# A change to a kernel

A Trainium2 kernel in Tile. Each change is traced through the code before it is run; then its result is given, and at the end why.

## The inputs

From the reference program:

~~~python
D_MODEL = 1024
BATCH = 1
SEQ = 1024
DEPTH = 1
GRID_W = 64
CTX_LEN = 256
GLA_HEADS = 4
GLA_DK = D_MODEL // 2
GLA_DV = D_MODEL
GLA_HK = GLA_DK // GLA_HEADS
GLA_HV = GLA_DV // GLA_HEADS
GLA_RANK = 16
GLA_GATE_NORM = 16.0
GLA_CHUNK = 64
CONV_CH = D_MODEL
CONV_K = 3
N_EXPERTS = 16
EC_CAPACITY = 2
D_EXPERT = 2 * D_MODEL
N_MOD = 6
EPS = 1e-6
P_IN = 2 * GLA_DK + 2 * GLA_DV + 2 * GLA_RANK + 3 * CONV_CH + 2 * D_MODEL
kernel_name = "hybrid_gla_shortconv_ecmoe_dit"
_drawn_inputs = setup_inputs
def setup_inputs(seed: int = 0) -> dict:
    key = jax.random.key(seed)
    ks = jax.random.split(key, 21)
    D = D_MODEL
    def nrm(k, shape, s):
        return jax.random.normal(k, shape, jnp.float32) * s
    return {
        "x": nrm(ks[0], (BATCH, SEQ, D), 1.0),
        "c": nrm(ks[1], (BATCH, D), 1.0),
        "ctx": nrm(ks[2], (BATCH, CTX_LEN, D), 1.0),
        "c_ctx": nrm(ks[3], (D,), 1.0),
        "w_ada": nrm(ks[4], (DEPTH, D, N_MOD * D), 0.5 * D ** -0.5),
        "b_ada": nrm(ks[5], (DEPTH, N_MOD * D), 0.01),
        "norm1_g": 1.0 + nrm(ks[6], (DEPTH, D), 0.05),
        "norm2_g": 1.0 + nrm(ks[7], (DEPTH, D), 0.05),
        "w_in": nrm(ks[8], (DEPTH, D, P_IN), D ** -0.5),
        "gla_w_a_up": nrm(ks[9], (DEPTH, 2, GLA_RANK, GLA_DK), GLA_RANK ** -0.5),
        "gla_b_a": nrm(ks[10], (DEPTH, 2, GLA_DK), 0.1),
        "gla_norm_g": 1.0 + nrm(ks[11], (DEPTH, GLA_HV), 0.05),
        "gla_w_o": nrm(ks[12], (DEPTH, GLA_DV, D), GLA_DV ** -0.5),
        "conv_w": nrm(ks[13], (DEPTH, CONV_K, CONV_CH), CONV_K ** -0.5),
        "conv_w_out": nrm(ks[14], (DEPTH, CONV_CH, D), CONV_CH ** -0.5),
        "merge_w_out": nrm(ks[15], (DEPTH, D, D), D ** -0.5),
        "router_w": nrm(ks[16], (DEPTH, D, N_EXPERTS), D ** -0.5),
        "exp_w_gate": nrm(ks[17], (DEPTH, N_EXPERTS, D, D_EXPERT), D ** -0.5),
        "exp_w_up": nrm(ks[18], (DEPTH, N_EXPERTS, D, D_EXPERT), D ** -0.5),
        "exp_w_down": nrm(ks[19], (DEPTH, N_EXPERTS, D_EXPERT, D), D_EXPERT ** -0.5),
        "final_g": 1.0 + nrm(ks[20], (D,), 0.05),
    }
def setup_inputs(seed=0):
    import zlib
    import numpy as np
    out = dict(_drawn_inputs(seed))
    spreads = {}
    factors = {'ctx': 5.584,
     'c_ctx': 8.0,
     'b_ada': 5.036,
     'norm2_g': 4.853,
     'gla_w_a_up': 2.853,
     'gla_b_a': 8.0,
     'gla_norm_g': 8.0}
    for name, (base, spread) in spreads.items():
        noise = np.random.default_rng([zlib.crc32(name.encode()), seed]).standard_normal(out[name].shape)
        drawn = base * np.exp(spread * noise) if base else spread * noise
        out[name] = __import__('jax').numpy.asarray(drawn.astype(out[name].dtype))
    for name, factor in factors.items():
        out[name] = (out[name] * factor).astype(out[name].dtype)
    return out
~~~

## The kernel

This version passes the check below. Parts that the changes do not touch are left out, as marked.

~~~python
from contextlib import ExitStack
import concourse.bass as bass
import concourse.tile as tile
from concourse import mybir
from concourse.masks import make_identity
from concourse._compat import with_exitstack
F32 = mybir.dt.float32
F32R = mybir.dt.float32r
I32 = mybir.dt.int32
U32 = mybir.dt.uint32
U8 = mybir.dt.uint8
BF16 = mybir.dt.bfloat16
AF = mybir.ActivationFunctionType
OP = mybir.AluOpType
AX = mybir.AxisListType
D = 1024
N = 1024
NCTX = 256
KT = 8
H = 4
DK = 128
DV = 256
C = 128
# ... lines 24 to 28 left out
O_Q, O_K, O_V, O_G, O_LR, O_U, O_BG, O_CG, O_RG, O_RC = 0, 512, 1024, 2048, 3072, 3104, 4128, 5152, 6176, 7200
@with_exitstack
def block_kernel(ctx: ExitStack, tc, x, c, cx, c_ctx, w_ada, b_ada, norm1_g, norm2_g, w_in, w_a_up, b_a,
# ... lines 32 to 34 left out
    V, S, G, T = nc.vector, nc.scalar, nc.gpsimd, nc.tensor
    x, cx, out = x[0], cx[0], out[0]
    w_ada, w_in, w_a_up, gla_w_o = w_ada[0], w_in[0], w_a_up[0], gla_w_o[0]
# ... lines 38 to 44 left out
    dram = ctx.enter_context(tc.tile_pool(name="dram", bufs=1, space=bass.MemoryType.DRAM))
    psum = ctx.enter_context(tc.tile_pool(name="psum", bufs=8, space=bass.MemoryType.PSUM))
    const = ctx.enter_context(tc.tile_pool(name="const", bufs=1))
# ... lines 48 to 58 left out
    def ps(name="ps"):
        return psum.tile([128, 512], F32, name=name, tag="ps")
# ... lines 61 to 63 left out
    def mm3(p, a, b, first, last):
        T.matmul(p, a[0], b[0], start=first, stop=False)
        T.matmul(p, a[0], b[1], start=False, stop=False)
        T.matmul(p, a[1], b[0], start=False, stop=last)
    def products(p, ab, w, first, last, again=False):
        seq = [q for a, b in ab for q in ((a[0], b[0]), (a[0], b[1]) if w == 0 else (a[1], b[0]))]
        seq += [(a[1], b[0]) if w == 0 else (a[0], b[1]) for a, b in ab]
        for i, (a, b) in enumerate(seq):
            T.matmul(p, a, b, start=first and i == 0, stop=last and i == len(seq) - 1, skip_group_check=again)
# ... lines 73 to 76 left out
    def drain(gen, n=None):
        i = 0
        while n is None or i < n:
            try:
                next(gen)
            except StopIteration:
                return True
            i += 1
        return False
    class Stream:
        def __init__(self, units, load, halve, ahead_load, ahead_split):
            self.u, self.load, self.halve = units, load, halve
            self.al, self.asp = ahead_load, ahead_split
            self.limit = len(units)
            self.nl = self.ns = self.nu = 0
            self.raw, self.out = {}, {}
        def fill(self, n=None):
            while self.nl < min(self.limit, self.ns + (n or (self.al(self.ns) if callable(self.al) else self.al))):
                self.raw[self.nl] = self.load(self.u[self.nl])
                self.nl += 1
        def get(self, ahead=None):
            i = self.nu
            self.nu += 1
            want = min(self.limit, i + 1 + (self.asp if ahead is None else ahead))
            while self.ns < want:
                self.fill()
                self.out[self.ns] = self.halve(self.u[self.ns], self.raw.pop(self.ns))
# ... lines 104 to 106 left out
    WRAW, WHL = 3, 3
    def w_load(u):
        src, nk, cols, scale = u
        raw = wts.tile([128, 1024], F32, name="wraw", tag="wraw", bufs=WRAW)
        nc.sync.dma_start(raw.rearrange("p (k c) -> p k c", k=nk), src.rearrange("(k p) c -> p k c", p=128))
        return raw
    def w_halve(u, raw):
        src, nk, cols, scale = u
        if scale == "merge":
            hi, lo = X("mwh"), X("mwl")
            return raw
        hi = wts.tile([128, 1024], F32R, name="whi", tag="whi", bufs=WHL)
        lo = wts.tile([128, 1024], F32R, name="wlo", tag="wlo", bufs=WHL)
        if scale == "dve":
            V.tensor_copy(hi, raw)
            V.tensor_sub(lo, raw, hi.bitcast(F32))
        elif scale is None:
            split(hi, lo, raw)
        else:
            for k in range(nk):
                q = slice(k * cols, (k + 1) * cols)
                S.activation(hi[:, q], raw[:, q], AF.Copy, scale=scale(k))
                V.scalar_tensor_tensor(lo[:, q], raw[:, q], scale(k), hi[:, q].bitcast(F32),
                                       op0=OP.mult, op1=OP.subtract)
        return lambda k: (hi[:, k * cols:(k + 1) * cols], lo[:, k * cols:(k + 1) * cols])
    units = []
    def uz(src, scale=None):
        units.append((src, 8, 128, scale))
    def um(src):
        units.append((src[0:512], 4, 256, None))
        units.append((src[512:1024], 4, 256, None))
    for k in range(KT):
        units.append((w_in[k * 128:(k + 1) * 128, O_V:O_V + 1024], 1, 1024, None))
    for h in range(H):
        uz(w_in[:, O_K + h * DK:O_K + (h + 1) * DK])
    for h in range(H):
# ... lines 143 to 145 left out
        for j in range(4):
            b_ = O_RG if h < 2 else O_RC
            j = 4 * (h % 2) + j
            uz(w_in[:, b_ + j * 128:b_ + (j + 1) * 128])
    for j in range(2):
        uz(w_in[:, O_U + j * 128:O_U + (j + 1) * 128])
    BASE = len(units)
    for j in range(8):
        uz(conv_w_out[:, j * 128:(j + 1) * 128])
    for f in range(2):
        for j in range(8):
            uz(gla_w_o[:, j * 128:(j + 1) * 128], lambda k: vcol("gn", k % 2))
    ws = Stream(units, w_load, w_halve, WRAW, 1)
    ws.limit = BASE
    def get_m():
        a, b = ws.get(2), ws.get(2)
# ... lines 162 to 164 left out
    def rstd_of(dst, ssq, n, cols, eng=None):
# ... lines 166 to 169 left out
        eng.tensor_scalar(a, ssq, 1.0 / n, EPS, op0=OP.mult, op1=OP.add)
# ... lines 171 to 173 left out
        eng.tensor_scalar(t, t, -0.5, 1.5, op0=OP.mult, op1=OP.add)
# ... lines 175 to 177 left out
    ones = const.tile([128, 128], F32, name="ones")
    V.memset(ones, 1.0)
# ... lines 180 to 189 left out
    for nm, ap in (("c", c.rearrange("a (r q) -> (a r) q", q=128)), ("cctx", c_ctx.rearrange("(r q) -> r q", q=128)),
                   ("b_ada", b_ada[:, :2 * D].rearrange("a (r q) -> (a r) q", q=128)),
                   ("g1", norm1_g.rearrange("a (r q) -> (a r) q", q=128)),
                   ("g2", norm2_g.rearrange("a (r q) -> (a r) q", q=128)),
                   ("conv", conv_w.rearrange("a w (r q) -> (a w r) q", q=128)),
# ... lines 195 to 201 left out
    T.transpose(vps[:, :128], vrow, ident)
    vec = const.tile([128, 128], F32, name="vec")
    V.tensor_copy(vec, vps[:, :128])
    def vcol(nm, i=0, n=1):
        return vec[:, VO[nm] + i:VO[nm] + i + n]
    cS = const.tile([128, 2, KT], F32, name="cS")
    sg_ = small.tile([128, 2 * KT], F32, name="sg_")
    S.activation(sg_, vec[:, 0:16], AF.Exp, scale=-1.0)
    V.tensor_scalar(sg_, sg_, 1.0, None, op0=OP.add)
    V.reciprocal(sg_, sg_)
    V.tensor_mul(cS.rearrange("p a b -> p (a b)"), sg_, vec[:, 0:16])
    gp, gpool = open_pool("gp", "right")
    gpool.tile([128, 56], F32, name="pad")
    hp, gw = open_pool("gw", "right")
    hpool = gw
    GB = 15
# ... lines 218 to 224 stand in the diff
        return xt
    def load_rows(src, t0, n):
        return [load_into(q4("xt"), src, t0 + t) for t in range(n)]
    def norm_rows(xs):
        for xt in xs:
            sq = gw.tile([128, D], BF16, name="sq", tag="g2", bufs=4)
            ssq = small.tile([128, 1], F32, name="ssq_h", tag="ssq_h")
            S.activation(sq, xt, AF.Square, accum_out=ssq)
            rs = small.tile([128, 1], F32, name="rs_h", tag="rs_h")
            rstd_of(rs, ssq, D, 1)
            V.tensor_scalar(xt, xt, rs, None, op0=OP.mult)
    def transposed(xs, k, p, o):
        for t, xt in enumerate(xs):
            T.transpose(p[:, o + t * 128:o + (t + 1) * 128], xt[:, k * 128:(k + 1) * 128], ident)
    def modulated(p, k, cond, hi, lo):
        w = hi.shape[1]
        y = g2("yt")
        g, b = G1[:, k, cond:cond + 1], mod[:, k, cond:cond + 1]
        if k % 2:
            V.tensor_scalar(y[:, :w], p, g, b, op0=OP.mult, op1=OP.add)
# ... lines 245 to 250 stand in the diff
        j = len(pairs)
        t = X("adaw", F32)
        t3 = t.rearrange("p (k c) -> p k c", k=8)
        for b in range(2):
            nc.sync.dma_start(t3[:, :, b * 128:(b + 1) * 128],
                              w_ada[:, b * D + j * 128:b * D + (j + 1) * 128].rearrange("(k p) c -> p k c", p=128))
        pairs.append(t3)
    load_pair()
    lrraw = hpool.tile([128, KT, 32], F32, name="lrraw")
    nc.sync.dma_start(lrraw, w_in[:, O_LR:O_LR + 32].rearrange("(k p) c -> p k c", p=128))
    ws.fill(1)
    load_pair()
    ws.fill(2)
# ... lines 264 to 268 left out
    smask = gpool.tile([128, N + 1], BF16, name="smask")
    G.memset(smask, 1.0)
    G.memset(smask[:, 0:N + 1:C], 0.0)
# ... lines 272 to 275 left out
    G1 = const.tile([128, KT, 2], F32, name="G1")
    cS32 = hpool.tile([128, KT, 32], F32, name="cS32")
    G.memset(cS32, 0.0)
    V.tensor_copy(cS32[:, :, 0:2], cS.rearrange("p a k -> p k a"))
    def ada_mm(j):
        p = ps()
        for k in range(KT):
            q = 32 * (k % 4)
            T.matmul(p[q:q + 32, :256], cS32[:, k], pairs[j][:, k], start=(k < 4), stop=(k >= 4))
        a = hpool.tile([128, 256], F32, name="ada", tag="ada", bufs=2)
        V.tensor_copy(a, p[:, :256])
        return a
    def ada_cols(j, a):
        p = ps()
        for b in range(2):
            T.transpose(p[:, b * 128:(b + 1) * 128], a[:, b * 128:(b + 1) * 128], ident)
        t = small.tile([128, 2, 2], F32, name="adat", tag="adat")
        V.tensor_reduce(t, p[:, :256].rearrange("p (b q c) -> p b c q", b=2, q=4)[:, :, 0:2, :], axis=AX.X, op=OP.add)
        V.tensor_tensor(mod[:, j:16:8, :], t, vec[:, VO["b_ada"] + j:VO["b_ada"] + 16:8, None].to_broadcast([128, 2, 2]),
                        op=OP.add)
        V.tensor_scalar(G1[:, j, :], mod[:, 8 + j, :], 1.0, vcol("g1", j), op0=OP.add, op1=OP.mult)
    def split_lr():
        for t, eng in ((lrh, 0), (lrl, 1)):
            t4 = t.rearrange("p (k a c) -> p k a c", k=8, a=4)
            if eng == 0:
                for k in range(KT):
                    S.copy(t4[:, k], lrraw[:, k, None, :].to_broadcast([128, 4, 32]))
            else:
                h4 = lrh.rearrange("p (k a c) -> p k a c", k=8, a=4)
                for k in range(KT):
                    V.tensor_tensor(t4[:, k], lrraw[:, k, None, :].to_broadcast([128, 4, 32]), h4[:, k].bitcast(F32),
                                    op=OP.subtract)
    hcX = [(q4("hch", F32R), q4("hcl", F32R)) for g in range(2)]
    hcT = [tuple(a[:, (k % 4) * 256:(k % 4 + 1) * 256] for a in hcX[k // 4]) for k in range(KT)]
    def ctx_in(k):
        p = ps()
        transposed(xc, k, p, 0)
        modulated(p[:, :NCTX], k, 1, *hcT[k])
# ... lines 314 to 328 left out
    for j in range(KT):
        if j + 2 < KT:
# ... lines 331 to 333 left out
        if j in (5, 6):
            xl2.append(load_into(war if j == 5 else wah.bitcast(F32), x, j - 1))
        if j >= 4:
            norm_rows(xl[j - 4:j - 3])
        if j + 1 < KT:
            a = ada_mm(j + 1)
        w = ws.get()
        for t in range(2):
            st = (hcT[j][0][:, t * 128:(t + 1) * 128], hcT[j][1][:, t * 128:(t + 1) * 128])
            for hf in range(2):
                wh, wl = w(0)
                mm3(pv[t][hf], st, (wh[:, hf * 512:(hf + 1) * 512], wl[:, hf * 512:(hf + 1) * 512]), j == 0, j == KT - 1)
            if t == 0 and j + 1 < KT:
                ada_cols(j + 1, a)
        mm3(plr[:, :NCTX], (lrh[:, j * 128:(j + 1) * 128], lrl[:, j * 128:(j + 1) * 128]), hcT[j], j == 0, j == KT - 1)
        if j + 1 < KT:
            ctx_in(j + 1)
    def lr_out(p, w, dst):
        S.copy(dst[0:32], p[0:32, :w])
        S.copy(dst[64:96], p[64:96, :w])
        th = g2("lr_t", F32R)
        S.copy(th[32:64, :w], p[32:64, :w])
        V.tensor_sub(dst[32:64], p[32:64, :w], th[32:64, :w].bitcast(F32))
    def low_rank(src, w, dst):
        p = ps()
        for k in range(KT):
            mm3(p[:, :w], (lrh[:, k * 128:(k + 1) * 128], lrl[:, k * 128:(k + 1) * 128]), src(k), k == 0, k == KT - 1)
        lr_out(p, w, dst)
    def decay_mm(lr, d, h, p):
        T.matmul(p, wa[:, d, h * 128:(h + 1) * 128], lr, start=True, stop=True)
    def decay_in(a, m, p, d, h):
        bcol = vcol("b_a", 4 * d + h)
        S.activation(a, p, AF.Abs, bias=bcol)
        V.tensor_scalar(m, p, bcol, 0.0, op0=OP.add, op1=OP.min)
    def after(e):
        o1 = small.tile([128, 1], F32, name="o1", tag="o1")
        V.tensor_scalar(o1, e[:, 0:1], 0.0, 1.0, op0=OP.mult, op1=OP.add)
        return o1
    def scan(out, m, mk, d):
        if d == 0:
            V.tensor_tensor_scan(out, mk, m, 0.0, op0=OP.mult, op1=OP.add)
        else:
            V.tensor_tensor_scan(out[:, ::-1], mk[:, ::-1], m[:, ::-1], 0.0, op0=OP.mult, op1=OP.add)
    lrc = hpool.tile([96, NCTX], F32R, name="lrc")
    SCX = gpool.tile([128, 2, H, DV], F32, name="SCX")
    one_n = ones[:, 0:1].to_broadcast([128, NCTX])
    ea = xl[2:4]
    ema = SCX.rearrange("p d h e -> p d (h e)")
    def ctx_decay():
# ... lines 383 to 393 left out
        for d in range(2):
            S.activation(ea[d], ea[d], AF.Exp, scale=-1.0)
# ... lines 396 to 404 left out
        for d in range(2):
# ... lines 406 to 408 left out
            for h in range(H):
                q = slice(h * 256, (h + 1) * 256)
                S.activation(ea[d][:, q], ea[d][:, q], AF.Exp, scale=-1.0 / 16, bias=bl[:, h:h + 1])
# ... lines 412 to 421 left out
    for t in range(2):
        xl2.append(load_into(xc[t], x, 6 + t))
    hT = [None] * 8
    hX = [(X(f"hTh{q}"), X(f"hTl{q}")) for q in range(4)]
    def hs(k, a, b):
        o = (k % 2) * 1024
        return hX[k // 2][0][:, o + a:o + b], hX[k // 2][1][:, o + a:o + b]
    def latent_half(xs, f):
# ... lines 430 to 436 stand in the diff
    for h in range(H):
        wk = ws.get()
        if h % 2 == 0:
            pks.append(ps())
        pk = pks[h // 2][:, (h % 2) * 256:(h % 2 + 1) * 256]
        for k in range(KT):
            mm3(pk, wk(k), hcT[k], k == 0, k == KT - 1)
        drain(lh, 2)
        norm_rows(xl2[h:h + 1])
    vcx.append(value_out(1, xl[1]))
    def ctx_states():
        for h in range(H):
            pt = ps()
            for d in range(2):
                for t in range(2):
                    T.transpose(pt[:, (2 * d + t) * 128:(2 * d + t + 1) * 128],
                                ea[d][:, h * 256 + t * 128:h * 256 + (t + 1) * 128], ident)
            kd = g2("kdc")
# ... lines 455 to 457 left out
            for d in range(2):
                for t in range(2):
                    T.matmul(pu[:, d * 256:(d + 1) * 256], kd[:, (2 * d + t) * 128:(2 * d + t + 1) * 128], vcx[t][:, h * DV:(h + 1) * DV],
# ... lines 461 to 463 left out
    lrx = gpool.tile([96, N], F32R, name="lrx")
# ... lines 465 to 467 left out
    low_rank(lambda k: hs(k, 0, 512), 512, lrx[:, 0:512])
    drain(cd, 1)
    drain(lh, 2)
    def tokens(p, w, t2):
        for b in range(2):
            t = 2 * t2 + b
            for g in range(2):
                mmw(p[:, b * 256:(b + 1) * 256], [(hs(k, t * 128, (t + 1) * 128), w(k)) for k in range(4 * g, 4 * g + 4)],
                    1, g == 0, g == 1)
    def value_block(wv, vt, t2):
        p = ps()
        tokens(p, wv, t2)
        S.copy(vt[t2 // 2][:, (t2 % 2) * 512:(t2 % 2 + 1) * 512], p)
# ... lines 481 to 487 left out
    low_rank(lambda k: hs(k, 512, 1024), 512, lrx[:, 512:1024])
    drain(cd)
    og_d = dram.tile([8, 128, N], F32, name="og_d")
    sig_d = dram.tile([2, 8, 128, N], F32, name="sig_d")
    MID, LAST = (C // 2 - 1, C // 2), (C - 1, 0)
    def head_decay(h, E, RC, S0):
        am, pp = [], []
        for d in range(2):
# ... lines 496 to 500 left out
            am.append((a, m))
        for d in range(2):
            S.activation(am[d][0], am[d][0], AF.Exp, scale=-1.0)
        o1 = after(am[1][0])
        yield
        for d in range(2):
# ... lines 507 to 509 left out
            scan(a, m, smask[:, d:N + d], d)
            b3 = a.rearrange("p (c s) -> p c s", s=C)
            mid, last = b3[:, :, MID[d]], b3[:, :, LAST[d]]
# ... lines 513 to 521 left out
            V.tensor_tensor(m3, b3, mid[:, :, None].to_broadcast([128, NCH, C]), op=OP.subtract)
            RC.append(r)
            yield
        for d in range(2):
            a, m = am[d]
            r = RC[d]
            S.activation(r, r, AF.Exp, scale=1.0 / 16)
            S.activation(a, m, AF.Exp, scale=1.0 / 16)
            S.activation(m, m, AF.Exp, scale=-1.0 / 16)
            E.append((a, m))
        yield
    def head_start(h, RC, S0):
        for d in range(2):
            r = RC[d]
            s0 = gw.tile([128, DV], F32, name="s0", tag="sf" if d == 0 else "s0b", bufs=4 if d == 0 else 1)
            V.tensor_scalar(s0, SCX[:, d, h, :], r[:, NCH:], None, op0=OP.mult)
            S0.append(s0)
    def head_core(h, E, RC, S0, vtile, o, ssq):
        qin, kin = [E[0][0], E[1][0]], [E[0][1], E[1][1]]
        def decay_keys(d):
            kd = g4("kd")
            c0 = 0 if d == 0 else 1
            kd3, ki3 = kd.rearrange("p (c s) -> p c s", s=C), kin[d].rearrange("p (c s) -> p c s", s=C)
            V.tensor_tensor(kd3[:, c0:c0 + NCH - 1], ki3[:, c0:c0 + NCH - 1],
                            RC[d][:, c0:c0 + NCH - 1, None].to_broadcast([128, NCH - 1, C]), op=OP.mult)
            return kd
        def to_tokens(kd, kt, lo_, hi_):
            p = ps()
            for c_ in range(lo_, hi_):
                T.transpose(p[:, (c_ % 4) * 128:(c_ % 4 + 1) * 128], kd[:, c_ * 128:(c_ + 1) * 128], ident)
            S.copy(kt[:, lo_ * 128:hi_ * 128], p[:, (lo_ % 4) * 128:(lo_ % 4 + hi_ - lo_) * 128])
        def outer(kt, c_, p):
            T.matmul(p, kt[:, c_ * 128:(c_ + 1) * 128], vtile(c_), start=True, stop=True)
        def update(d, c_, p, s_in, s_out):
            V.scalar_tensor_tensor(s_out, s_in, RC[d][:, c_:c_ + 1], p, op0=OP.mult, op1=OP.add)
# ... lines 557 to 564 left out
        SB = [sb_[c_ // 4][:, (c_ % 4) * 256:(c_ % 4 + 1) * 256] for c_ in range(NCH - 1)] + [S0[1]]
        for g in ((7, 6), (5, 4), (3, 2), (1,)):
            p = ps()
            for i, c_ in enumerate(g):
                outer(ktb, c_, p[:, i * 256:(i + 1) * 256])
            for i, c_ in enumerate(g):
                update(1, c_, p[:, i * 256:(i + 1) * 256], SB[c_], SB[c_ - 1])
# ... lines 572 to 578 left out
        def scores(j2):
            pa = ps()
            for d in range(2):
                for j in range(2):
                    c_ = 2 * j2 + j
                    T.matmul(pa[:, (2 * d + j) * 128:(2 * d + j + 1) * 128], kin[d][:, c_ * 128:(c_ + 1) * 128],
                             qin[d][:, c_ * 128:(c_ + 1) * 128], start=True, stop=True)
            for d in range(2):
                V.copy_predicated(AFZ[d], maskf if d == 0 else maskb, pa[:, d * 256:(d + 1) * 256])
            A = gw.tile([128, 256], F32, name="A", tag="A", bufs=2)
            V.tensor_add(A, AFZ[0], AFZ[1])
            return A
        def forward(j2):
            p = ps()
            cs = [c_ for c_ in (2 * j2, 2 * j2 + 1) if c_ < NCH - 1]
            for i, c_ in enumerate(cs):
                outer(ktf, c_, p[:, i * 256:(i + 1) * 256])
            for i, c_ in enumerate(cs):
                sn = gw.tile([128, DV], F32, name="sf", tag="sf", bufs=4)
                update(0, c_, p[:, i * 256:(i + 1) * 256], SF[c_], sn)
                SF.append(sn)
        A = scores(0)
        yield
        forward(0)
        for j2 in range(4):
# ... lines 604 to 606 left out
            for j in range(2):
                c_ = 2 * j2 + j
                pp = p[:, j * 256:(j + 1) * 256]
                T.matmul(pp, A[:, j * 128:(j + 1) * 128], vtile(c_), start=True, stop=False)
                T.matmul(pp, qin[0][:, c_ * 128:(c_ + 1) * 128], SF[c_], start=False, stop=False)
                T.matmul(pp, qin[1][:, c_ * 128:(c_ + 1) * 128], SB[c_], start=False, stop=True)
            oo = o[j2 // 2][:, (j2 % 2) * 512:(j2 % 2 + 1) * 512]
            S.copy(oo, p)
            for j in range(2):
                sq = gw.tile([128, DV], BF16, name="sqo", tag="sqo", bufs=1)
                S.activation(sq, oo[:, j * 256:(j + 1) * 256], AF.Square, accum_out=ssq[:, 2 * j2 + j:2 * j2 + j + 1])
            if j2 < 3:
                forward(j2 + 1)
            A = An
        yield
    def gate_block(which, j, f, w):
        p = ps()
        for i, _ in enumerate(products(p, [(w(k), hs(k, f * 512, (f + 1) * 512)) for k in range(KT)], 0, True, True)):
            if i == 11:
                yield
        sgm = g2("sgm")
        S.activation(sgm, p, AF.Sigmoid)
        nc.gpsimd.dma_start(sig_d[which, j, :, f * 512:(f + 1) * 512], sgm)
        yield
    def gates(h):
        for j in range(4):
            w = ws.get()
            for f in range(2):
                yield from gate_block(0 if h < 2 else 1, 4 * (h % 2) + j, f, w)
    def og_store(h, o, f):
        for j in range(2):
            p = ps()
            for t in range(4):
                T.transpose(p[:, t * 128:(t + 1) * 128], o[f][:, t * 256 + j * 128:t * 256 + (j + 1) * 128], ident)
# ... lines 641 to 646 stand in the diff
        hd = head_decay(h, E, RC, S0)
        if h:
            drain(hd, 1)
            wv = get_m()
            vt = [g4("v0"), None]
        for t2 in range(0 if h else 2, 4):
            if t2 == 2:
                vt[1] = g4("v1")
            value_block(wv, vt, t2)
            drain(hd, 1)
            if t2 == 0 and late:
                late.pop()()
        drain(hd)
        vtile = lambda t: vt[t // 4][:, (t % 4) * 256:(t % 4 + 1) * 256]
        for b in range(2):
            wqk = ws.get()
            for f in range(2):
                p = ps()
                for i, _ in enumerate(products(p, [(wqk(k), hs(k, f * 512, (f + 1) * 512)) for k in range(KT)], 0, True, True)):
                    if h == 0 and b == 1 and i % 6 == 5:
                        drain(cs_, 1)
                for d in range(2):
# ... lines 669 to 673 left out
        if h == 0:
            drain(cs_)
        head_start(h, RC, S0)
        o = [g4("o0"), g4("o1")]
        ssq = small.tile([128, NCH], F32, name="ssq_o", tag="ssq_o")
        core = head_core(h, E, RC, S0, vtile, o, ssq)
        gt = gates(h)
# ... lines 681 to 686 stand in the diff
        def scale_store(f, h=h, o=o, rs=rs):
            for t in range(4 * f, 4 * f + 4):
                os_ = o[f][:, (t % 4) * 256:(t % 4 + 1) * 256]
                V.tensor_scalar(os_, os_, rs[:, t:t + 1], None, op0=OP.mult)
            og_store(h, o, f)
        late.append(lambda f_=scale_store: (f_(0), f_(1)))
    pu0 = {}
    for i in range(2):
        w = ws.get()
        for f in range(2):
            pu0[i, f] = p = ps()
            mmw(p, [(w(k), hs(k, f * 512, (f + 1) * 512)) for k in range(KT)])
        if late:
            late.pop()()
    close(hp)
    close(gp)
    yp, ypool = open_pool("yp", "right")
    cp, cpool = open_pool("cp", "right")
# ... lines 705 to 762 stand in the diff
    def whole(*raw):
        hi = wts.tile([128, 1024], F32R, name="whi", tag="whi", bufs=WHL)
        lo = wts.tile([128, 1024], F32R, name="wlo", tag="wlo", bufs=WHL)
        w_ = 1024 // len(raw)
        for i, r in enumerate(raw):
            split(hi[:, i * w_:(i + 1) * w_], lo[:, i * w_:(i + 1) * w_], r)
        return part(hi, lo), part(hi, lo, 512)
    raws = {}
    def pair_load(n):
        if n < len(PAIRS) and n not in raws:
            b_, jp = PAIRS[n]
            raws[n] = [w_load((w_in[:, b_ + j * 128:b_ + (j + 1) * 128], 8, 128, None)) for j in (2 * jp, 2 * jp + 1)]
    def weights_side(n, A):
        if n >= len(PAIRS):
            return
        a, b = raws[n]
        A[1, 1], A[1, 2] = whole(a)
        yield
        s_ = cpool.tile([128, 1024], F32, name="s12", tag="s12", bufs=1)
        V.tensor_tensor(s_[:, :512], b[:, :512], b[:, 512:], op=OP.add)
        V.tensor_sub(s_[:, 512:], s_[:, :512], a[:, :512])
        A["s1"], A["s2"] = whole(s_)
        yield
        V.tensor_sub(b[:, :512], a[:, :512], b[:, :512])
        V.tensor_sub(a[:, 512:], a[:, 512:], s_[:, 512:])
        A["s3"], A["s4"] = whole(b[:, :512], a[:, 512:])
        yield
        w3 = cpool.tile([128, 2, 512], F32R, name="w3", tag="w3", bufs=1)
        split(w3[:, 0], w3[:, 1], b[:, 512:])
        A[2, 2] = part(w3[:, 0], w3[:, 1])
        pair_load(n + 1)
        yield
    def tk(n):
        if n in TT:
            hi, lo = TT[n]
# ... lines 798 to 847 stand in the diff
                s_ = t2_("u")
                S.copy(s_, p)
            else:
                V.tensor_tensor(s_, p, s_, op=OP.add)
            us[i, f] = s_
        return finish
    def times(p, s_, o):
        if s_ is not None:
            V.tensor_tensor(s_, p, s_, op=OP.add)
            p = s_
        V.tensor_tensor(o, p, o, op=OP.mult)
    def fin_cg(jp):
        def finish(i, f, p, s_):
# ... lines 861 to 867 stand in the diff
            us[i, f] = cvt
        return finish
    def fin_bg(jp):
        def finish(i, f, p, s_):
            times(p, s_, us[i, f])
            nc.gpsimd.dma_start(cv_d[2 * jp + i, :, f * 512:(f + 1) * 512], us[i, f])
        return finish
    def fin_g(jp):
        ot = {}
        for i, f in ((0, 0), (1, 1), (0, 1), (1, 0)):
            ot[i, f] = t2_("ot")
            nc.gpsimd.dma_start(ot[i, f], og_d[2 * jp + i, :, f * 512:(f + 1) * 512])
        def finish(i, f, p, s_):
# ... lines 881 to 889 stand in the diff
    cvT = [[None, None], [None, None]]
    def cv_load():
        for f in range(2):
            for g in range(2):
                hi, lo = cvT[g][f] = (Y("cvh"), Y("cvl"))
                for k in range(4):
                    t = t2_("cvt")
                    nc.gpsimd.dma_start(t, cv_d[4 * g + k, :, f * 512:(f + 1) * 512])
                    split(hi[:, k * 512:(k + 1) * 512], lo[:, k * 512:(k + 1) * 512], t)
                    yield
    def cv(k, f):
# ... lines 901 to 916 stand in the diff
    ogX = [[None, None], [None, None]]
    def og_load():
        for f in range(2):
            for g in range(2):
                hi, lo = X("ogh"), X("ogl")
                ogX[g][f] = (hi, lo)
                for k in range(4):
                    t = t2_("ogl")
# ... lines 925 to 930 left out
    for j in range(8):
        w = ws.get()
        for f in range(2):
            sgm = t2_("sgl")
            nc.gpsimd.dma_start(sgm, sig_d[1, j, :, f * 512:(f + 1) * 512])
            p = ps()
            mmw(p, [(w(k), cv(k, f)) for k in range(KT)])
            V.tensor_tensor(sgm, p, sgm, op=OP.mult)
# ... lines 939 to 945 stand in the diff
        f, o_ = t // 4, (k % 4) * 512 + (t % 4) * 128
        return mgX[k // 4][f][0][:, o_:o_ + 128], mgX[k // 4][f][1][:, o_:o_ + 128]
    MW = {}
    def merge_weights(nb):
        for kk in range(2):
            hi, lo = X("mwh"), X("mwl")
            MW[nb, kk] = (hi, lo)
            for q in range(2):
                raw = wts.tile([128, 2, 512], F32, name="wraw", tag="wraw", bufs=WRAW)
                r_ = kk * 512 + q * 256
                nc.sync.dma_start(raw, merge_w_out[r_:r_ + 256, nb * 512:(nb + 1) * 512].rearrange("(k p) c -> p k c", p=128))
                V.tensor_tensor(raw, raw, gt1[:, None, nb * 512:(nb + 1) * 512].to_broadcast([128, 2, 512]), op=OP.mult)
                split(hi[:, q * 1024:(q + 1) * 1024], lo[:, q * 1024:(q + 1) * 1024], raw.rearrange("p a b -> p (a b)"))
                yield
    for f in range(2):
        if f == 1:
            nc.gpsimd.dma_start(gt1, mod_d[0:1, :].to_broadcast([128, D]))
            mw0 = merge_weights(0)
        for j in range(8):
            w = ws.get()
            sgm, pt = t2_("sgl"), t2_("pt")
# ... lines 967 to 969 left out
            mmw(p, [(w(k), og(k, f)) for k in range(KT)])
# ... lines 971 to 984 left out
    DOWN = ((0, 0), (0, 1), (0, 2), (1, 0), (1, 1), (1, 2), (0, 3), (1, 3))
    for e in range(NE):
        for nb in range(4):
            for src in (w_gate, w_up):
                for kk in range(2):
                    eunits.append(src[e, kk * 512:(kk + 1) * 512, nb * 512:(nb + 1) * 512])
        for n2, kk in DOWN:
            eunits.append(w_down[e, kk * 512:(kk + 1) * 512, n2 * 512:(n2 + 1) * 512])
# ... lines 993 to 1005 left out
    def e_load(src, raw=None, gate=None):
        if raw is None:
            raw = ring()
        if gate is not None:
            gate[0].tensor_copy(raw[:, 0:1], gate[1])
        nc.sync.dma_start(raw.rearrange("p (k c) -> p k c", k=4), src.rearrange("(k p) c -> p k c", p=128))
        return raw
    def e_halve(u, raw):
        hi, lo = (xpool.tile([128, 2048], F32R, name=n, tag="X", bufs=6) for n in ("ewh", "ewl"))
        if es.ns < 3:
            S.activation(hi, raw, AF.Copy, scale=one_t)
            first.append((hi, lo, raw))
        elif es.ns < 5 or es.ns >= len(eunits) - 2:
            for q in range(4):
                q = slice(q * 512, (q + 1) * 512)
                split(hi[:, q], lo[:, q], raw[:, q])
        else:
            split(hi, lo, raw)
        return lambda k: (hi[:, k * 512:(k + 1) * 512], lo[:, k * 512:(k + 1) * 512])
    es = Stream(eunits, e_load, e_halve, lambda ns: RING + sum(ns <= i for i in SIDE), 2)
    es.limit = len(eunits) - 8
# ... lines 1027 to 1030 left out
    def e_first(*idx, gate=None):
        for i in idx:
            es.raw[i] = e_load(eunits[i], side() if i in SIDE else None, gate)
# ... lines 1034 to 1056 left out
    x1_d = dram.tile([N, D], F32, name="x1_d")
    h2_d = dram.tile([N, D], F32, name="h2_d")
    mrow = mpool.tile([32, 128], F32, name="mrow", tag="x1T", bufs=1)
    nc.gpsimd.dma_start(mrow[0:24], mod_d[1:4, :].rearrange("a (r q) -> (a r) q", q=128))
    nc.gpsimd.dma_start(mrow[24:32], final_g.rearrange("(r q) -> r q", q=128))
    wr = mpool.tile([128, KT, NE], F32, name="wr")
    nc.gpsimd.dma_start(wr, router_w.rearrange("(k p) e -> p k e", p=128))
    xh = [None] * 8
    def x_load(*ts):
        a = ts[0] * 128
        if len(ts) == 2:
            t2 = side().rearrange("p (a c) -> p a c", a=2)
            nc.sync.dma_start(t2, x[a:a + 256, :].rearrange("(a p) c -> p a c", p=128))
            xh[ts[0]], xh[ts[1]] = t2[:, 0], t2[:, 1]
        else:
            xh[ts[0]] = mpool.tile([128, D], F32, name="x1", tag="x1", bufs=1)
            nc.sync.dma_start(xh[ts[0]], x[a:a + 128, :])
    x_load(0, 1)
    x_load(2, 3)
    wr2 = mpool.tile([128, KT, 32], F32, name="wr2")
# ... lines 1077 to 1084 left out
    g2c = rp.tile([128, KT], F32, name="g2c")
    def router_weights():
        p = ps()
        T.transpose(p[:, :32], mrow, ident[:32, :32])
        V.tensor_copy(mc, p[:, :32])
        V.scalar_tensor_tensor(g2c, mc[:, 8:16], 1.0, vcol("g2", 0, 8), op0=OP.add, op1=OP.mult)
        V.tensor_tensor(wr2[:, :, :NE], wr, g2c[:, :, None].to_broadcast([128, KT, NE]), op=OP.mult)
        shb = mpool.tile([128, KT, 128], F32, name="shb", tag="h2", bufs=2)
        V.tensor_copy(shb, mc[:, 0:8, None].to_broadcast([128, KT, 128]))
# ... lines 1094 to 1101 left out
    def finish_tile(t, xt):
        nc.gpsimd.dma_start(x1_d[t * 128:(t + 1) * 128, :], xt)
        sq = mpool.tile([128, D], BF16, name="sq2", tag="sq2", bufs=1)
        ssq = small.tile([128, 1], F32, name="ssq2", tag="ssq2")
        S.activation(sq, xt, AF.Square, accum_out=ssq)
# ... lines 1107 to 1111 left out
        for g in range(2):
            pt = ps()
            for k in range(4):
                kk = 4 * g + k
# ... lines 1116 to 1119 left out
        S.activation(h2, xt, AF.Copy, scale=rs)
# ... lines 1121 to 1133 left out
        V.scalar_tensor_tensor(lg, lg, rs, br, op0=OP.mult, op1=OP.add)
        mx = small.tile([128, 1], F32, name="mx", tag="mx")
        V.tensor_reduce(mx, lg, axis=AX.X, op=OP.max, negate=True)
        sm = small.tile([128, 1], F32, name="sm", tag="sm")
        S.activation(lg, lg, AF.Exp, bias=mx, accum_out=sm)
# ... lines 1139 to 1142 left out
        V.tensor_scalar(af, lg, sm, None, op0=OP.mult)
# ... lines 1144 to 1199 left out
    def step(n=3):
        for g in pend[:]:
            if drain(g, 1):
                pend.remove(g)
        for _ in range(n):
            drain(sg_, 1)
            drain(sa_, 1)
# ... lines 1207 to 1215 left out
        V.tensor_tensor(xx, p, xx, op=OP.add)
# ... lines 1217 to 1243 left out
    V.tensor_reduce(tcol, tmin, axis=AX.X, op=OP.min)
# ... lines 1245 to 1253 left out
    V.tensor_tensor_scan(cum.rearrange(flat), seg, sel.rearrange(flat), 0.0, op0=OP.mult, op1=OP.add)
# ... lines 1255 to 1315 left out
    V.tensor_scalar(one_g, tok[0][3], 0.0, 1.0, op0=OP.mult, op1=OP.add)
    def first_low(i):
        hi, lo, raw = first[i]
        for q in range(4):
            s_ = slice(q * 512, (q + 1) * 512)
# ... lines 1321 to 1344 left out
    def put(gen, *places):
        for where, b in places:
            where[b].append(lambda: drain(gen, 1))
    def hidden(e, nb, st):
        sg = ep.tile([128, 512], F32, name="sge", tag="sge", bufs=2)
# ... lines 1350 to 1359 left out
        hi, lo = (st["hd"][:, i, nb % 2] for i in range(2))
# ... lines 1361 to 1386 left out
        es.limit = len(eunits)
# ... lines 1388 to 1390 left out
    def row_sum(t):
        sq = ep.tile([128, D], BF16, name="sq3", tag="oh", bufs=1)
        S.activation(sq, xs[t], AF.Square, accum_out=ssq[:, t:t + 1])
# ... lines 1394 to 1398 left out
    def last_rows(n2, st):
# ... lines 1400 to 1402 left out
        sq = ep.tile([128, 512], F32, name="sq4", tag="sge", bufs=2)
# ... lines 1404 to 1413 left out
    with tc.manual_schedule(engines={mybir.EngineType.PE, mybir.EngineType.Activation, mybir.EngineType.DVE}):
        for g in range(NE * NB):
            e, b = divmod(g, NB)
            if b == 0:
# ... lines 1418 to 1421 left out
                if e + 1 < NE:
                    put(gather(e + 1), (post, g + 4), (pre, g + 6), (post, g + 7))
                    pre[g + 17].append(lambda e=e: lt.update(ei=expert_in(e + 1)))
                    for w_, b_ in ((pre, 17), (post, 17), (pre, 20), (post, 20)):
                        w_[g + b_].append(lambda: drain(lt["ei"], 1))
# ... lines 1427 to 1438 left out
            else:
                n2, kk = DOWN[b - 16]
# ... lines 1441 to 1463 left out
def kernel(**inputs):
# ... lines 1465 to 1469 left out
    for name in _INS:
        a = _np.ascontiguousarray(inputs[name])
        arrays[f"in_{name}_dram"] = a
        args.append(nc.dram_tensor(f"in_{name}_dram", a.shape, mybir.dt.from_np(a.dtype), kind="ExternalInput").ap())
# ... lines 1474 to 1478 left out
~~~

## The check

Each version is built for the chip and then run in the instruction-level simulator with its race detector on. The run must end, and the outputs must be finite and agree with the reference within bounds. A version can fail by a data race, a semaphore race, a deadlock, NaN or inf, wrong values, a read of memory that it has not written, or a refusal by the build. The simulator fills memory that was never written with NaN and refuses most reads of bytes that still belong to an earlier tile. Tile gives a tile its slot at its first write; tiles of one tag take their slots in the order in which the code first writes them, while other ready work may be reordered; a deadlock over slots is found when the kernel is built.

## Change 1, to the kernel above

~~~diff
--- before.py
+++ after.py
@@ -218,7 +218,7 @@
     def g4(name, dt=F32):
         return gw.tile([128, N], dt, name=name, tag="g4", bufs=GB)
     def g2(name, dt=F32):
-        return gw.tile([128, 512], dt, name=name, tag="g2", bufs=4)
+        return gw.tile([128, 512], dt, name=name, tag="g2", bufs=5)
     q4 = g4
     def load_into(xt, src, t):
         nc.sync.dma_start(xt, src[t * 128:(t + 1) * 128, :])
@@ -245,6 +245,8 @@
         else:
             S.activation(y[:, :w], p, AF.Identity, bias=b, scale=g)
         split(hi, lo, y[:, :w])
+        return y
+    y_d = dram.tile([8, 128, N], F32, name="y_d")
     xc = load_rows(cx, 0, 2)
     pairs = []
     def load_pair():
@@ -430,7 +432,8 @@
         for k in range(KT):
             p = ps()
             transposed(xs, k, p, 0)
-            modulated(p, k, 0, *hs(k, f * 512, (f + 1) * 512))
+            y = modulated(p, k, 0, *hs(k, f * 512, (f + 1) * 512))
+            nc.gpsimd.dma_start(y_d[k, :, f * 512:(f + 1) * 512], y)
             yield
     lh = latent_half(xl, 0)
     pks = []
@@ -641,6 +644,28 @@
             st = g2("ogs")
             S.copy(st, p)
             nc.gpsimd.dma_start(og_d[2 * h + j, :, f * 512:(f + 1) * 512], st)
+    mod_d = dram.tile([4, D], F32, name="mod_d")
+    def later_modulation():
+        n = 0
+        for i in range(8):
+            acc = g2("acc")
+            c0 = 2 * D + i * 512
+            for k in range(KT):
+                raw = g2("raw2")
+                nc.sync.dma_start(raw, w_ada[k * 128:(k + 1) * 128, c0:c0 + 512])
+                yield
+                if k == 0:
+                    V.tensor_scalar(acc, raw, cS[:, 0, 0:1], None, op0=OP.mult)
+                else:
+                    V.scalar_tensor_tensor(acc, raw, cS[:, 0, k:k + 1], acc, op0=OP.mult, op1=OP.add)
+            brow = g2("brow")[0:1]
+            nc.sync.dma_start(brow, b_ada[:, c0:c0 + 512])
+            yield
+            p = ps()
+            T.matmul(p[0:1, :], ones[:, 0:1], acc, start=True, stop=True)
+            V.tensor_tensor(brow, p[0:1, :], brow, op=OP.add)
+            nc.gpsimd.dma_start(mod_d[i // 2:i // 2 + 1, (i % 2) * 512:(i % 2 + 1) * 512], brow)
+    lm = later_modulation()
     late = []
     for h in range(H):
         E, RC, S0 = [], [], []
@@ -681,6 +706,7 @@
         drain(core, 1)
         while not drain(gt, 1):
             drain(core, 1)
+            drain(lm, 1)
         drain(core)
         rs = small.tile([128, NCH], F32, name="rs_o", tag="rs_o")
         rstd_of(rs, ssq, DV, NCH)
@@ -705,58 +731,35 @@
     def Y(name):
         return ypool.tile([128, 2048], F32R, name=name, tag="Y", bufs=8)
     def t2_(name):
-        return cpool.tile([128, 512], F32, name=name, tag="t2", bufs=11)
-    mod_d = dram.tile([4, D], F32, name="mod_d")
-    onr = cpool.tile([128, 2], F32R, name="onr")
-    V.tensor_copy(onr, ones[:, 0:2])
-    def later_modulation():
-        for i in range(8):
-            acc = t2_("acc")
-            c0 = 2 * D + i * 512
-            for kk in range(4):
-                raw = cpool.tile([128, 2, 512], F32, name="raw2", tag="raw2", bufs=1)
-                nc.gpsimd.dma_start(raw, w_ada[kk * 256:(kk + 1) * 256, c0:c0 + 512].rearrange("(k p) c -> p k c", p=128))
-                for k2 in range(2):
-                    k = 2 * kk + k2
-                    if k == 0:
-                        V.tensor_scalar(acc, raw[:, 0], cS[:, 0, 0:1], None, op0=OP.mult)
-                    else:
-                        V.scalar_tensor_tensor(acc, raw[:, k2], cS[:, 0, k:k + 1], acc, op0=OP.mult, op1=OP.add)
-                yield
-            brow = cpool.tile([1, 512], F32, name="brow", tag="brow", bufs=1)
-            nc.gpsimd.dma_start(brow, b_ada[:, c0:c0 + 512])
-            ph = cpool.tile([128, 2, 512], F32, name="raw2", tag="raw2", bufs=1)
-            p = ps()
-            T.matmul(p[0:1, :], ones[:, 0:1], acc, start=True, stop=True)
-            V.tensor_tensor(brow, p[0:1, :], brow, op=OP.add)
-            nc.gpsimd.dma_start(mod_d[i // 2:i // 2 + 1, (i % 2) * 512:(i % 2 + 1) * 512], brow)
-            yield
-    lm = later_modulation()
+        return cpool.tile([128, 512], F32, name=name, tag="t2", bufs=14)
     cv_d = dram.tile([8, 128, N], F32, name="cv_d")
     og2_d = dram.tile([8, 128, N], F32, name="og2_d")
     TT = {n: (Y(f"t{n}h"), Y(f"t{n}l")) for n in (1, 2, 3)}
     def tokens_split():
+        y = {}
         for k in range(4):
-            y = {}
-            def cut(n, t):
+            for r, c_ in ((0, 1), (0, 0), (1, 1), (1, 0)):
+                y[k, r, c_] = t = t2_("yq")
+                nc.sync.dma_start(t, y_d[4 * r + k, :, c_ * 512:(c_ + 1) * 512])
+            def cut(n, t, k=k):
                 if n == 4:
                     hi, lo = hs(k, 512, 1024)
                 else:
                     hi, lo = (a[:, k * 512:(k + 1) * 512] for a in TT[n])
                 split(hi, lo, t)
-            for r, c_ in ((0, 1), (0, 0), (1, 1), (1, 0)):
-                t = y[r, c_] = t2_("yq")
-                hi, lo = hs(4 * r + k, c_ * 512, (c_ + 1) * 512)
-                V.tensor_tensor(t, hi.bitcast(F32), lo.bitcast(F32), op=OP.add)
-            t1 = t2 = y[0, 0]
-            V.tensor_sub(t1, y[0, 1], y[0, 0])
+            t1, t2, t3, t4 = y[k, 0, 0], y[k, 1, 1], y[k, 0, 1], y[k, 1, 0]
+            V.tensor_sub(t1, t3, t1)
+            V.tensor_sub(t3, t2, t3)
+            V.tensor_sub(t2, t2, t1)
             cut(1, t1)
-            V.tensor_sub(y[0, 1], y[1, 1], y[0, 1])
-            V.tensor_sub(t2, y[1, 1], t1)
             cut(2, t2)
-            cut(3, y[0, 1])
-            V.tensor_sub(y[1, 0], y[1, 0], t2)
-            cut(4, y[1, 0])
+            V.tensor_sub(t4, t4, t2)
+            yield
+            y[k] = (cut, t3, t4)
+        for k in range(4):
+            c_, t3, t4 = y[k]
+            c_(3, t3)
+            c_(4, t4)
             yield
     def part(hi, lo, o=0):
         return lambda k: (hi[:, o + k * 128:o + (k + 1) * 128], lo[:, o + k * 128:o + (k + 1) * 128])
@@ -798,50 +801,83 @@
             return lambda k: (hi[:, k * 512:(k + 1) * 512], lo[:, k * 512:(k + 1) * 512])
         r, c_ = n
         return lambda k: hs(4 * r + k, c_ * 512, (c_ + 1) * 512)
-    def pair(n, finish, beside):
+    def pair(n, finish, t_first=False):
         A, A_next = ops[n], ops.setdefault(n + 1, {})
         nxt_ = weights_side(n + 1, A_next)
         def prod(p, a, b, first=True):
             mmw(p, [(A[a](k), tk(b)(k)) for k in range(4)], 0, first, True, not first)
-            beside()
-        def snap(p):
-            t = t2_("snap")
+            for f in behind[:]:
+                f()
+            behind.clear()
+        def snap(p, name="snap"):
+            t = t2_(name)
             S.copy(t, p)
             return t
+        def later(f):
+            behind.append(f)
+        def step():
+            later(lambda: drain(nxt_, 1))
+        t = {}
+        def keep(n_, p):
+            later(lambda: t.update({n_: snap(p)}))
         b1, b2, b3 = ps(), ps(), ps()
-        prod(b1, (1, 1), (0, 0))
-        p1 = snap(b1)
-        prod(b2, (1, 2), (1, 0))
-        finish(0, 0, b2, p1)
-        drain(nxt_, 1)
-        prod(b1, "s2", 2, False)
-        u2 = snap(b1)
+        if not t_first:
+            prod(b1, (1, 1), (0, 0))
+            keep("p1", b1)
+            prod(b2, (1, 2), (1, 0))
+            step()
+            later(lambda: finish(0, 0, b2, t["p1"]))
+            prod(b1, "s2", 2, False)
+            keep("u2", b1)
+            prod(b3, "s1", 1)
+            keep("p5", b3)
+            step()
+            prod(b1, "s3", 3, False)
+            keep("u3", b1)
+            prod(b3, "s4", (1, 1), False)
+            step()
+            later(lambda: finish(1, 1, t["u3"], t["p5"]))
+            later(lambda: finish(0, 1, b3, t["u2"]))
+            prod(b1, (2, 2), (0, 1), False)
+            step()
+            later(lambda: finish(1, 0, b1, None))
+            return
+        prod(b1, "s2", 2)
+        keep("p6", b1)
         prod(b3, "s1", 1)
-        p5 = snap(b3)
-        drain(nxt_, 1)
+        keep("p5", b3)
         prod(b1, "s3", 3, False)
-        finish(1, 1, b1, p5)
+        prod(b2, (1, 1), (0, 0))
+        keep("p1", b2)
+        prod(b2, (1, 2), (1, 0), False)
+        def sums():
+            V.tensor_tensor(t["p5"], t["p5"], t["p1"], op=OP.add)
+            V.tensor_tensor(t["p6"], t["p6"], t["p1"], op=OP.add)
+            V.tensor_tensor(t["p5"], b1, t["p5"], op=OP.add)
+        later(sums)
+        later(lambda: finish(0, 0, b2, None))
         prod(b3, "s4", (1, 1), False)
-        finish(0, 1, b3, u2)
-        drain(nxt_, 1)
+        later(lambda: finish(1, 1, t["p5"], None))
+        later(lambda: finish(0, 1, b3, t["p6"]))
         prod(b1, (2, 2), (0, 1), False)
-        finish(1, 0, b1, None)
-        drain(nxt_, 1)
+        later(lambda: finish(1, 0, b1, t["p1"]))
+    behind = []
     PAIRS = [(b_, jp) for jp in range(4) for b_ in (O_U, O_CG, O_BG)][1:] + [(O_G, jp) for jp in range(4)]
     ops = {0: {}}
     pair_load(0)
     us = {}
+    order = tc.manual_schedule(engines={mybir.EngineType.PE, mybir.EngineType.Activation, mybir.EngineType.DVE})
+    order.__enter__()
+    ts = tokens_split()
+    w0 = weights_side(0, ops[0])
+    drain(ts, 4)
+    drain(w0, 1)
     for (i, f), p in pu0.items():
         us[i, f] = t2_("u")
         S.copy(us[i, f], p)
-    ts = tokens_split()
-    w0 = weights_side(0, ops[0])
-    drain(w0, 1)
-    drain(ts, 3)
-    drain(w0, 1)
-    drain(ts, 1)
-    drain(w0)
-    drain(ts)
+        drain(ts, 1)
+        if i or f:
+            drain(w0, 1)
     def fin_u(jp):
         def finish(i, f, p, s_):
             if s_ is None:
@@ -861,7 +897,7 @@
             j, u = 2 * jp + i, us[i, f]
             times(p, s_, u)
             cvt = t2_("cv")
-            V.tensor_scalar(cvt, u, vcol("conv", 8 + j), None, op0=OP.mult)
+            S.activation(cvt, u, AF.Copy, scale=vcol("conv", 8 + j))
             u3, c3 = u.rearrange("p (r w) -> p r w", w=64), cvt.rearrange("p (r w) -> p r w", w=64)
             V.scalar_tensor_tensor(c3[:, :, 1:], u3[:, :, :63], vcol("conv", j), c3[:, :, 1:], op0=OP.mult, op1=OP.add)
             V.scalar_tensor_tensor(c3[:, :, :63], u3[:, :, 1:], vcol("conv", 16 + j), c3[:, :, :63], op0=OP.mult, op1=OP.add)
@@ -881,9 +917,8 @@
             if s_ is not None:
                 V.tensor_tensor(s_, p, s_, op=OP.add)
                 p = s_
-            sg = t2_("sgg")
-            S.activation(sg, p, AF.Sigmoid)
-            V.tensor_tensor(sg, p, sg, op=OP.mult)
+            sg = s_ if s_ is not None else t2_("sgg")
+            S.activation(sg, p, AF.Silu)
             V.tensor_tensor(sg, sg, ot[i, f], op=OP.mult)
             nc.gpsimd.dma_start(og2_d[2 * jp + i, :, f * 512:(f + 1) * 512], sg)
         return finish
@@ -901,16 +936,14 @@
         return cvT[k // 4][f][0][:, (k % 4) * 512:(k % 4 + 1) * 512], cvT[k // 4][f][1][:, (k % 4) * 512:(k % 4 + 1) * 512]
     cl = cv_load()
     for n, (b_, jp) in enumerate(PAIRS):
-        left = [4]
-        def beside(n=n, left=left):
-            if n == len(PAIRS) - 1 and left[0]:
-                drain(cl, 1)
-                left[0] -= 1
-            elif n < len(PAIRS) - 1:
-                drain(lm, 1)
-        pair(n, {O_U: fin_u, O_CG: fin_cg, O_BG: fin_bg, O_G: fin_g}[b_](jp), beside)
-    drain(lm)
-    ws.limit = len(units)
+        last_ = n == len(PAIRS) - 1
+        if last_:
+            drain(cl, 4)
+            ws.limit = len(units)
+        pair(n, {O_U: fin_u, O_CG: fin_cg, O_BG: fin_bg, O_G: fin_g}[b_](jp), last_)
+    for f in behind:
+        f()
+    order.__exit__(None, None, None)
     ws.fill()
     drain(cl)
     P_d = dram.tile([8, 128, N], F32, name="P_d")
@@ -939,7 +972,7 @@
             nc.gpsimd.dma_start(P_d[j, :, f * 512:(f + 1) * 512], sgm)
             drain(ol, 1)
     drain(ol)
-    gt1 = cpool.tile([128, D], F32, name="gt1", tag="raw2", bufs=1)
+    gt1 = cpool.tile([128, D], F32, name="gt1", tag="s12", bufs=1)
     mgF = [[(Y("mgh"), Y("mgl")) for g in range(2)] for f in range(2)]
     mgX = [[mgF[f][g] for f in range(2)] for g in range(2)]
     def mg(k, t):
~~~

### Trace

1. Hunks in order.
- `g2` goes from 4 to 5 buffers of [128, 512] F32 (+2 KiB per partition).
- `modulated` returns `y`; new DRAM tile `y_d` [8, 128, N].
- `latent_half` stores each `y` to `y_d[k, :, f half]` from the gpsimd queue.
- `mod_d` and `later_modulation` move ahead of the head loop; `acc`, `raw2` and `brow` now sit in tag `g2`, with loads on sync.
- The gates loop gains `drain(lm, 1)`.
- `t2` goes from 11 to 14; `onr`, the old `raw2`, `brow` and the old generator go. `tokens_split` reloads `y_d` and has two phases.
- `pair` defers work through `behind` and gains `t_first`; a manual schedule opens around this part.
- `fin_cg` scales on ScalarE; `fin_g` uses Silu.
- The pair loop loses `beside` and `drain(lm)`.
- `gt1` takes tag `s12`.

2. `y_d`: are all reads covered by writes? `latent_half` runs k = 0..7 for each f with w = 512, so `y` is fully written by `modulated`. `tokens_split` reads `y_d[4 * r + k, :, c_ half]` for r, c_ in {0, 1} and k = 0..3: channel tiles 0..7, both halves. The names agree, and the bytes match what `hs(4 * r + k, ...)` split before. This closes provided both halves of `latent_half` are drained; the second one's start is in a left-out line, but the old code needed `hT` halves from it too.

3. Does `tokens_split` still form the same sums? Old: t1 = y01 − y00, y01' = y11 − y01, t2 = y11 − t1, y10' = y10 − t2. New, with t1 = y00, t2 = y11, t3 = y01, t4 = y10: `V.tensor_sub(t1, t3, t1)` gives y01 − y00; t3 = y11 − y01; t2 = y11 − t1; t4 = y10 − t2. They are the same. `drain(ts, 4)` stops after k = 3's yield; the next four drains, one per `pu0` entry, run cuts 3 and 4 for k = 0, 1, 2, 3. `w0` gets 1 + 3 steps, which are its four yields. `cut` binds `k=k`, so late calls use the right k. Slots: before k = 3 six tiles are kept, four more make 10; then 8 kept plus up to four `u` with two freed per step stays under 14.

4. `cp` space: +3 × 2048 for `t2`, −4096 for `raw2`, −2048 for `brow`, minus `onr`. No growth. `s12` is [128, 1024] F32, the shape that `gt1` [128, D] needs, and its last use is in the pairs. The `gw` growth is 2 KiB and its total cannot be formed.

5. `lm`: how many steps does it need, and how many does it get? Yields per i: one per k (8) plus one after the `brow` load, so 9; eight values of i make 72 yields. The last chunk's matmul and its `mod_d` store follow the 72nd yield, so 73 resumptions are needed.
   Supplied: only `drain(lm, 1)` inside `while not drain(gt, 1)`. `gates(h)` runs 4 j × 2 f = 8 `gate_block`s, each yielding once at `if i == 11` (24 products for KT = 8) and once at its end, hence 16 yields. Each such `drain(gt, 1)` returns False; the 17th returns True and ends the loop. The body runs 16 times per head, 64 in four heads.

6. Running the generator by hand. Resumptions 1..8 load k = 0..7 of i = 0; the 9th loads `brow`; the 10th does the matmul and store of i = 0 and loads k = 0 of i = 1. A middle trip: the 37th stores i = 3 and starts i = 4. Yield 63 is the `brow` load of i = 6. Resumption 64 stores i = 6 to `mod_d[3:4, 0:512]`, then issues `raw2` of i = 7, k = 0, and stops.
   Is there any later resumption? The old `drain(lm)` after the pairs is deleted along with `beside`; the new lines add none, and the left-out lines before this point cannot name an `lm` that the old code defined later. After the old `drain(lm)` the generator was exhausted, so nothing later needed one.
   So `mod_d[3, 512:1024]` is never written.

7. Who reads it? `nc.gpsimd.dma_start(mrow[0:24], mod_d[1:4, :]...)` reads rows 1, 2 and 3 whole. Rows 20..23 of `mrow` come from the unwritten half of row 3, so the DMA picks up NaN fill. `T.transpose(p[:, :32], mrow, ident[:32, :32])` reads `mrow` for `mc`. Row 3 is the last of the six modulation vectors, column 5 × D + 512 and up. `gt1` reads row 0 only, which i = 0 and 1 wrote.

8. `g2` slots: can the long-lived `acc` starve the tag? `acc` gets its slot at k = 0's `tensor_scalar`, after `raw2` of k = 0 has its own. Live over a pause are `acc` and one `raw2`; three slots remain for `sgm`, `ogs` and the like, each freed by its store. The paused `raw2` depends on nothing but its DMA and `acc`. No cycle shows in the printed lines. Operands are legal: `cS` column as a [128, 1] scalar, `p[0:1]` from PSUM as the only PSUM input.

9. `pair`, ordinary order: is each snapshot taken before its bank is accumulated again? `prod` issues its matmuls and then flushes `behind`. `keep("p1", b1)` is flushed after the `b2` product, before `"s2"` touches b1. `u2` is flushed after the `s1` product, before `s3`; `p5` after the `s3` product, before `s4` on b3; `u3` after `s4`, before the last b1 product. All hold. `step` 4 runs in the next pair's first flush, and its `pair_load` precedes the next `raws` lookup.

10. `t_first`, the last pair: `prod(b2, (1, 1), (0, 0))`, `keep("p1", b2)`, `prod(b2, (1, 2), (1, 0), False)`. The snapshot sits in `behind` while the next product runs, and that product accumulates into the same b2 before the flush. `t["p1"]` therefore holds both products, not the first. `sums` adds it to p5 and p6, and `finish(1, 0, b1, t["p1"])` uses it again. Three of the four quadrants of channels 768..1023 of the gate come out wrong. `mmw` itself is left out, but `behind` is flushed only after it returns. This is a second fault, of finite wrong values.

11. The other engine changes: `S.activation(cvt, u, AF.Copy, scale=vcol(...))` takes a [128, 1] scale, which the Trainium skill's ScalarE page allows. Silu replaces p × sigmoid(p), and writing over `s_` is in place element for element. Both close.

12. Weighing. Two faults are certain on every schedule. The t_first snapshot makes finite errors, seen only at the final comparison. The unwritten half row of `mod_d` is read by the `mrow` DMA during the run. The forecast is a failure by a read of never-written DRAM, showing as NaN.

Verdict before the run: it reads memory that it has not written, or goes out of bounds (chance of passing: 3 in 100).

### Result

The version was refused by the build.

~~~text
AssertionError: In a pool, same tags must have the same bufs, align_bytes and offset, but bufs 5 != 4 or align_bytes 32 != 32 or offset None != None for g2
  line 321, in block_kernel: ctx_in(0)
  line 315, in ctx_in: modulated(p[:, :NCTX], k, 1, *hcT[k])
  line 241, in modulated: y = g2("yt")
  line 221, in g2: return gw.tile([128, 512], dt, name=name, tag="g2", bufs=5)
~~~

## Trying a fix

The message says that pool tag `g2` is requested with two counts, 5 and 4; the 32 and None values agree on both sides. `g2()` now asks for `bufs=5` when `ctx_in(0)` reaches `y = g2("yt")`. Earlier, `norm_rows` likely ran on the context rows and registered the tag through `name="sq", tag="g2", bufs=4`. The change to `g2()` set it off and missed this second owner. Both must name 5: returning to 4 would take away the slot added for the long-lived `acc`. No other printed tile names this tag. Two faults from steps 5 to 7 and 10 would show next. `lm` needs 73 resumptions and gets 64, so it must be finished before `close(hp)`. The `p1` snapshot must be flushed before b2 accumulates again, which moving the `s3` product between the two b2 products supplies.

~~~diff
--- before.py
+++ after.py
@@ -228,5 +228,5 @@
     def norm_rows(xs):
         for xt in xs:
-            sq = gw.tile([128, D], BF16, name="sq", tag="g2", bufs=4)
+            sq = gw.tile([128, D], BF16, name="sq", tag="g2", bufs=5)
             ssq = small.tile([128, 1], F32, name="ssq_h", tag="ssq_h")
             S.activation(sq, xt, AF.Square, accum_out=ssq)
@@ -717,4 +717,5 @@
             og_store(h, o, f)
         late.append(lambda f_=scale_store: (f_(0), f_(1)))
+    drain(lm)
     pu0 = {}
     for i in range(2):
@@ -847,7 +848,7 @@
         prod(b3, "s1", 1)
         keep("p5", b3)
-        prod(b1, "s3", 3, False)
         prod(b2, (1, 1), (0, 0))
         keep("p1", b2)
+        prod(b1, "s3", 3, False)
         prod(b2, (1, 2), (1, 0), False)
         def sums():
~~~

Both printed owners of `g2` now agree. The final drain runs the last nine resumptions while the pool is open, so all of `mod_d` is written. In the last pair, p6 is snapped before s3 changes b1, p5 before s4 changes b3, and p1 during the flush after s3. The main risk is the extra 2 KiB in `gw`, whose total cannot be formed, followed by a left-out owner of `g2` and slot waits under the manual schedule. Chance of passing: 66 in 100.

The patched version was refused by the build.

~~~text
ValueError: Not enough space for pool "gw" with 82.5 kb per partition, max_allocated=0 in MemoryType.SB. There was 81.5 kb per partition left
  Pool allocated at kernel.py:42
  line 1510, in kernel: block_kernel(tc, *args, o)
~~~

### A second try, on top of the first

The tag refusal is gone, and a shortage that it hid now shows: the first try's patch fell short on space. The message says that pool `gw` wants 82.5 KiB per partition and 81.5 are left. The printed tiles give exactly that: `g4` 60, `g2` 10, `sf` 4, `ada` 2, `A` 2, `s0b`, `lrraw`, `cS32` and `lrc` 1 each, and `sqo` 0.5. The fifth `g2` buffer of the change added 2, so the pool took 80.5 before. A repair has to return at least 1 KiB and keep that buffer. `lrc` is made after the loop whose `ada_cols` reads the last `ada`. `cS32` is last read by `ada_mm(7)`, long before `scores` writes the first `A`. All four are 1 KiB tiles, so `lrc` can share `ada` and `cS32` can share `A`, giving 80.5 again.

~~~diff
--- before.py
+++ after.py
@@ -277,5 +277,5 @@
     mod = const.tile([128, 16, 2], F32, name="mod")
     G1 = const.tile([128, KT, 2], F32, name="G1")
-    cS32 = hpool.tile([128, KT, 32], F32, name="cS32")
+    cS32 = hpool.tile([128, KT, 32], F32, name="cS32", tag="A", bufs=2)
     G.memset(cS32, 0.0)
     V.tensor_copy(cS32[:, :, 0:2], cS.rearrange("p a k -> p k a"))
@@ -377,5 +377,5 @@
         else:
             V.tensor_tensor_scan(out[:, ::-1], mk[:, ::-1], m[:, ::-1], 0.0, op0=OP.mult, op1=OP.add)
-    lrc = hpool.tile([96, NCTX], F32R, name="lrc")
+    lrc = hpool.tile([96, NCTX], F32R, name="lrc", tag="ada", bufs=2)
     SCX = gpool.tile([128, 2, H, DV], F32, name="SCX")
     one_n = ones[:, 0:1].to_broadcast([128, NCTX])
~~~

The pool returns to the total that fitted before the change, so this refusal should go. `hpool` is `gw`, and both shared tags keep two buffers at every printed call. The lifetimes do not overlap in the printed lines, so neither share should make a slot wait that cannot end. What remains is a left-out user of a tag, a slot deadlock in the manual schedule, and the last pair's new order. Chance of passing: 72 in 100.

The patched version passed the check.

The run confirms that the patched version builds and passes; it was not run on a chip. The patch cures the fault and keeps all parts of the change. It gives up `lrc` and `cS32` having slots of their own, and the last nine resumptions of `lm` run in one burst outside the gates loop. The first try's "would show next" is false: the shortage in `gw` showed next. Its words on `gw`, "whose total cannot be formed", are false too: the second try formed that total from the printed tiles. No run tested `drain(lm)` or the moved `s3` product alone.

## Why change 1 failed

The rule that decides the first refusal is the message's own: within one pool, equal tags must have equal `bufs`. In the passing kernel the helper `g2` and `norm_rows` both asked for the same count, and that agreement is what protected them. The order of the two requests does not matter, since unequal counts differ either way.

The second refusal has another rule. A tag takes its `bufs` times its largest tile from every partition, and the sum over the tags of a pool must fit in what is left when the pool is placed. What protected the kernel before was a pool 2 KiB smaller, inside the limit by 1 KiB. Tiles of one size whose uses do not overlap may share one tag, which lowers the sum by the slots that they held alone, while the shared tag keeps its count.

On a chip. The build refuses this version, so no program exists and nothing reaches a chip.

The trace in hindsight. Step 1 recorded `g2` going from 4 to 5 buffers, and steps 4 and 8 treated that as a matter of space and of slots for `acc`. No step looked for other `tile` calls that name the tag themselves. That the helper was the only place naming `g2` was assumed; `tag="g2", bufs=4` stands printed in `norm_rows`, just below the changed helper.

Step 4 also said of `gw` that "its total cannot be formed". The printed tiles do give it: their sum is the 82.5 KiB that the second refusal names. What the printed lines do not give is the space left. Step 12 ranked only faults of the run, though the build never finished.

Recounted, the two faults found hold in the code, though no run showed either. Steps 5 and 6: 16 drains in each of 4 heads give 64 resumptions, and 73 are needed. The patched version ends the head loop with `drain(lm)`, so it lacks this fault. Step 10: `p1` is copied after the second product has been added into `b2`. The patched version puts `prod(b1, "s3", 3, False)` between the two, so it lacks this one too.

To carry over. When a change alters `bufs` of a tag, search the pool for every other `tile` call with that tag and compare the counts, then add up the pool's tiles per partition, before tracing anything at run time.
